# A change to a kernel

A Trainium2 kernel in raw Bass. Each change is traced through the code before it is run; then its result is given, and at the end why.

## The inputs

From the reference program:

~~~python
D_MODEL = 1024
BATCH = 1
SEQ = 1024
DEPTH = 1
HEAD_DIM = 128
ATTN_GROUPS = ((128, 1), (512, 4), (2048, 16))
N_GROUPS = 3
HEADS_PER_GROUP = 4
ATTN_QKV_W = N_GROUPS * HEADS_PER_GROUP * HEAD_DIM
ATTN_OUT = HEADS_PER_GROUP * HEAD_DIM
CONV_CH = 512
CONV_WIDTH = 31
N_MEM = 256
N_XHEADS = 4
XATTN_W = N_XHEADS * HEAD_DIM
N_BRANCH = 3
D_FF = 2816
FFN_CONV_WIDTH = 3
N_BUCKETS = 32
MAX_DISTANCE = 2048
N_REL_HEADS = N_GROUPS * HEADS_PER_GROUP
RMS_EPS = 1e-6
LN_EPS = 1e-5
N_IN = 3 * ATTN_QKV_W + 2 * CONV_CH + XATTN_W + N_BRANCH * D_MODEL
IN_SPLITS = (ATTN_QKV_W, 2 * ATTN_QKV_W, 3 * ATTN_QKV_W,
             3 * ATTN_QKV_W + CONV_CH, 3 * ATTN_QKV_W + 2 * CONV_CH,
             3 * ATTN_QKV_W + 2 * CONV_CH + XATTN_W)
kernel_name = "hybrid_gated_dilated_conformer_block"
_drawn_inputs = setup_inputs
def setup_inputs(seed: int = 0) -> dict:
    key = jax.random.key(seed)
    ks = iter(jax.random.split(key, 32))
    nrm = lambda shape, scale: scale * jax.random.normal(next(ks), shape, jnp.float32)
    L = DEPTH
    return {
        "x": nrm((BATCH, SEQ, D_MODEL), 1.0),
        "mem": nrm((BATCH, N_MEM, D_MODEL), 1.0),
        "rel_bias_table": nrm((N_BUCKETS, N_REL_HEADS), 0.2),
        "attn_norm_w": 1.0 + nrm((L, D_MODEL), 0.02),
        "w_in": nrm((L, D_MODEL, N_IN), D_MODEL ** -0.5),
        "b_gate": nrm((L, N_BRANCH * D_MODEL), 0.02),
        "q_norm_w": 1.0 + nrm((L, N_GROUPS, HEAD_DIM), 0.02),
        "k_norm_w": 1.0 + nrm((L, N_GROUPS, HEAD_DIM), 0.02),
        "w_attn_o": nrm((L, ATTN_OUT, D_MODEL), ATTN_OUT ** -0.5),
        "conv_dw_w": nrm((L, CONV_WIDTH, CONV_CH), CONV_WIDTH ** -0.5),
        "conv_dw_b": nrm((L, CONV_CH), 0.02),
        "conv_ln_w": 1.0 + nrm((L, CONV_CH), 0.02),
        "conv_ln_b": nrm((L, CONV_CH), 0.02),
        "w_conv_o": nrm((L, CONV_CH, D_MODEL), CONV_CH ** -0.5),
        "mem_norm_w": 1.0 + nrm((L, D_MODEL), 0.02),
        "w_mem_kv": nrm((L, D_MODEL, 2 * XATTN_W), D_MODEL ** -0.5),
        "xq_norm_w": 1.0 + nrm((L, HEAD_DIM), 0.02),
        "xk_norm_w": 1.0 + nrm((L, HEAD_DIM), 0.02),
        "w_cross_o": nrm((L, XATTN_W, D_MODEL), XATTN_W ** -0.5),
        "w_out": nrm((L, D_MODEL, D_MODEL), D_MODEL ** -0.5),
        "ffn_norm_w": 1.0 + nrm((L, D_MODEL), 0.02),
        "w_up": nrm((L, D_MODEL, 2 * D_FF), D_MODEL ** -0.5),
        "ffn_conv_w": nrm((L, FFN_CONV_WIDTH, 2 * D_FF), FFN_CONV_WIDTH ** -0.5),
        "ffn_conv_b": nrm((L, 2 * D_FF), 0.02),
        "w_down": nrm((L, D_FF, D_MODEL), D_FF ** -0.5),
    }
def setup_inputs(seed=0):
    import zlib
    import numpy as np
    out = dict(_drawn_inputs(seed))
    spreads = {}
    factors = {'rel_bias_table': 4.21,
     'attn_norm_w': 6.904,
     'b_gate': 8.0,
     'q_norm_w': 8.0,
     'k_norm_w': 8.0,
     'conv_dw_b': 22.068,
     'conv_ln_w': 33.485,
     'conv_ln_b': 35.491,
     'mem_norm_w': 8.0,
     'xq_norm_w': 8.0,
     'xk_norm_w': 8.0,
     'ffn_norm_w': 15.25,
     'ffn_conv_b': 15.006}
    for name, (base, spread) in spreads.items():
        noise = np.random.default_rng([zlib.crc32(name.encode()), seed]).standard_normal(out[name].shape)
        drawn = base * np.exp(spread * noise) if base else spread * noise
        out[name] = __import__('jax').numpy.asarray(drawn.astype(out[name].dtype))
    for name, factor in factors.items():
        out[name] = (out[name] * factor).astype(out[name].dtype)
    return out
~~~

## The kernel

This version passes the check below. Parts that the changes do not touch are left out, as marked.

~~~python
import math
from contextlib import ExitStack
import numpy as np
import concourse.bass as bass
from concourse import mybir
F32 = mybir.dt.float32
F32R = mybir.dt.float32r
ALU = mybir.AluOpType
ACT = mybir.ActivationFunctionType
AX = mybir.AxisListType
P = 128
S = 1024
D = 1024
NT = S // P
KT = D // P
CW = 512
# ... lines 17 to 24 left out
FT = CONV_CH // P
# ... lines 26 to 28 left out
NU = D_FF // P
# ... lines 30 to 44 left out
V_DW_B = V_XK + 1
# ... lines 46 to 85 left out
def build(nc, x, mem, rel_bias_table, attn_norm_w, w_in, b_gate, q_norm_w, k_norm_w, w_attn_o, conv_dw_w,
# ... lines 87 to 93 left out
    with ctx:
        bottom = (nc.sbuf_base + 63) // 64 * 64
        def at(name, offset, shape, dt=F32):
            return nc.alloc_sbuf_tensor_at(name, [P] + shape, dt, offset=bottom + offset)
        slot_bytes = CW * 4
        stage = at("stage", 0, [RING, CW])
        whi = at("whi", RING * slot_bytes, [RING, CW], F32R)
        wlo = at("wlo", 2 * RING * slot_bytes, [RING, CW], F32R)
        ACTS = 3 * RING * slot_bytes
        act_hi = at("act_hi", ACTS, [KT, S], F32R)
        act_lo = at("act_lo", ACTS + KT * S * 4, [KT, S], F32R)
        SMALL = ACTS + 2 * KT * S * 4
# ... lines 106 to 119 left out
        FREE = (STATS + 536 + 511) // 512 * 512
# ... lines 121 to 124 left out
        group_out = [nc.dram_tensor(f"group_out{g}", (S, NH * HD + 2 * NH), F32).ap() for g in range(NG)]
        h_dram = nc.dram_tensor("h_scratch", (S, D), F32).ap()
# ... lines 127 to 129 left out
        w_hi = sem("w_hi")
# ... lines 131 to 141 left out
        def split_lo(dve, turn, pos):
            dve.wait_ge(w_hi, RING * turn + pos + 1)
            nc.vector.tensor_tensor(wlo[:, pos, :], stage[:, pos, :], whi[:, pos, :].bitcast(F32),
                              ALU.subtract).then_inc(w_lo[pos % 2], 1)
# ... lines 146 to 163 left out
        for b, gate in enumerate((2, 1, 0)):
# ... lines 165 to 181 left out
        def token_gemm(pe, index, turn, lhs, first, last, between=None):
            if index >= 2:
                pe.wait_ge(gemm_freed, index - 1)
            for k in range(KT):
# ... lines 186 to 190 left out
                elif k == KT - 1:
# ... lines 192 to 194 left out
        def wait_gemm(eng, index):
# ... lines 196 to 201 left out
            elif chunk == BASE_GLU // RING:
# ... lines 203 to 227 left out
        class Rows:
            def __init__(self, before, rows, junk, tiles, batch, wcol, hi, lo, stat=0, banks=lambda b: (4, 5, 6, 7)):
                self.rows, self.junk, self.tiles, self.batch, self.wcol = rows, junk, tiles, batch, wcol
                self.hi, self.lo, self.stat, self.banks = hi, lo, stat, banks
# ... lines 232 to 243 left out
        def rows_pool(pool, r, b):
            s = slice(r.stat + b * r.batch, r.stat + (b + 1) * r.batch)
            pool.wait_ge(row_ss, r.tile0 + (b + 1) * r.batch)
            nc.gpsimd.tensor_scalar(row_meansq[:, s], row_sumsq[:, s], 1.0 / D, RMS_EPS, ALU.mult,
                                    ALU.add).then_inc(row_ms, 1)
# ... lines 249 to 266 left out
        def rows_parts(r, b, which):
            for k in which:
# ... lines 269 to 271 left out
                yield n, w, psum[:, r.bank(b, k), 0:r.batch * P], r.hi[:, k, cols], r.lo[:, k, cols]
        def rows_act_hi(act, r, b, which=range(KT)):
            for n, w, src, hi, _ in rows_parts(r, b, which):
                act.wait_ge(row_tr, n + 1)
                nc.scalar.activation(hi, src, ACT.Copy, scale=w).then_inc(row_hi, 1)
        def rows_dve_lo(dve, r, b, which=range(KT)):
            for n, w, src, hi, lo in rows_parts(r, b, which):
                dve.wait_ge(row_hi, n + 1)
                nc.vector.scalar_tensor_tensor(lo, src, w, hi.bitcast(F32), ALU.mult,
                                               ALU.subtract).then_inc(row_lo, 1)
# ... lines 282 to 296 left out
        new_kv = [at("new_" + name, FREE + 74752 + i * 4096, shape, F32R) for i, (name, shape) in enumerate(MEM_KV)]
# ... lines 298 to 365 left out
        def norm_dve_sum(dve, n, sq):
            dve.wait_ge(hn_sq, n + 1)
            nc.vector.tensor_reduce(sumsq[:, 0:NH], sq[:].rearrange("p (h d) -> p h d", h=NH), AX.X,
                                    ALU.add).then_inc(hn_ss, 1)
        def norm_pool(pool, n):
            pool.wait_ge(hn_ss, n + 1)
            nc.gpsimd.tensor_scalar(meansq[:, 0:NH], sumsq[:, 0:NH], 1.0 / HD, RMS_EPS, ALU.mult,
                                    ALU.add).then_inc(hn_ms, 1)
# ... lines 374 to 392 left out
        def norm_act_hi(act, n, wcol, hi, free=None):
# ... lines 394 to 396 left out
            nc.scalar.activation(hi, bank2_heads, ACT.Copy, scale=vecs[:, wcol:wcol + 1]).then_inc(hn_hi, 1)
        def norm_dve_lo(dve, n, wcol, hi, lo):
            dve.wait_ge(hn_hi, n + 1)
            nc.vector.scalar_tensor_tensor(lo, bank2_heads, vecs[:, wcol:wcol + 1], hi.bitcast(F32), ALU.mult,
                                           ALU.subtract).then_inc(hn_lo, 1)
        def values_hi(act, n, index, hi):
            wait_gemm(act, index)
            nc.scalar.copy(hi, psum[:, index % 2, :]).then_inc(v_hi_done, 1)
        def values_lo(dve, n, index, hi, lo):
            dve.wait_ge(v_hi_done, n + 1)
            nc.vector.tensor_tensor(lo, psum[:, index % 2, :], hi.bitcast(F32), ALU.subtract).then_inc(gemm_freed, 1)
# ... lines 408 to 531 left out
        off = FREE
        kT = [at("k_hi", off, [NH, S], F32R), at("k_lo", off + 16384, [NH, S], F32R)]
        vT = [at("v_hi", off + 32768, [NT, CW], F32R), at("v_lo", off + 49152, [NT, CW], F32R)]
        bact = [at("bact_hi", FREE, [FT, S], F32R), at("bact_lo", FREE + 16384, [FT, S], F32R)]
        mkT = [at("mk_hi", FREE + 32768, [NH, N_MEM], F32R), at("mk_lo", FREE + 36864, [NH, N_MEM], F32R)]
        mv = [at("mv_hi", FREE + 40960, [MT, CW], F32R), at("mv_lo", FREE + 45056, [MT, CW], F32R)]
        off += 65536
        sq = at("sq", off, [CW])
        qn = at("qn", off + 2048, [CW])
        qT = [at("q_hi", off + 4096, [NH, P], F32R), at("q_lo", off + 6144, [NH, P], F32R)]
        sc = at("sc", off + 8192, [NH, 2 * P])
        hankel = at("hankel", off + 8192, [NH, 2 * P])
        pt = [at("pt_hi", off + 12288, [2 * NH * P], F32R), at("pt_lo", off + 16384, [2 * NH * P], F32R)]
        bias = at("bias", off + 20480, [NH, 2 * P])
        ob = at("ob", off + 24576, [2, CW])
        merged = at("merged", FREE + 32768, [KT, S])
# ... lines 548 to 550 left out
        X_ROWS = FREE + 65536 + FT * (S + 32) * 4 + 2 * S * 4
        x_sq = at("x_sq", X_ROWS, [CW])
        x_qn = at("x_qn", X_ROWS + 2048, [CW])
        glu_sig = at("glu_sig", FREE, [FT, S])
# ... lines 555 to 600 left out
        def feature_half(pe, bank, slots, acts, f, half, first, last, done, between=None):
            for k, s in enumerate(slots):
# ... lines 603 to 611 left out
                elif half == 1 and k == len(slots) - 1:
# ... lines 613 to 615 left out
        def wait_feature(eng, done, n):
# ... lines 617 to 619 left out
            elif chunk == 0:
# ... lines 621 to 625 left out
        def gate_features(pe, before, slots, step=None, start=0):
            for f in range(start, 4):
# ... lines 628 to 630 left out
                for half in range(2):
                    feature_half(pe, n % 2 * 2, slots, act_pair, f, half, f == 0 and half == 0,
                                 f == 3 and half == 1, gate_done,
                                 step and (lambda k, base=(2 * f + half) * KT: step(base + k)))
# ... lines 635 to 643 left out
        u = at("u", FREE + 65536, [FT, S + 32])
        acc = at("acc", FREE + 65536 + FT * (S + 32) * 4, [S])
# ... lines 646 to 651 left out
        acc_odd = at("acc_odd", FREE + 65536 + FT * (S + 32) * 4 + 4096, [S])
        conv_taps = [[(f, tap) for tap in reversed(range(CONV_W))] for f in range(FT)]
        def in_turn(a, b):
            return [step for pair in zip(a, b) for step in pair]
# ... lines 656 to 663 left out
        def conv_step(dve, n):
            f, tap = conv_list[n]
            w, total, src = conv_weight(f, tap), conv_sum[f], u[:, f, tap:tap + S]
            if tap < CONV_W - 1 and (f, tap + 1) in conv_list:
                dve.wait_ge(conv_done, conv_list.index((f, tap + 1)) + 1)
            if tap == CONV_W - 1:
# ... lines 670 to 675 left out
                step = nc.vector.tensor_scalar(total, src, w, vecs[:, V_DW_B + f:V_DW_B + f + 1], ALU.mult, ALU.add)
            else:
                step = nc.vector.scalar_tensor_tensor(u[:, f, 0:S] if tap == 0 else total, src, w, total,
                                                      ALU.mult, ALU.add)
            step.then_inc(conv_done, 1)
        conv_steps = iter(range(N_CONV))
        def conv(dve, count):
            for _, n in zip(range(count), conv_steps):
# ... lines 684 to 850 left out
        def tiles_dve(dve, part, free_time):
            first, end = part[0], part[-1] + 1
            for i in range(first, end + 4):
# ... lines 854 to 876 left out
                if tl:
# ... lines 878 to 881 left out
                    if tl.kind == "Q":
# ... lines 883 to 887 left out
                        nc.vector.tensor_tensor(src, heads_scores[:, :, 0:tl.width], bias[:, :, 2 * P - tl.width:],
                                                ALU.add).then_inc(s_read, 1)
# ... lines 890 to 896 left out
                if tl:
                    c = NH * tl.width
                    dve.wait_ge(pt_hi_done, tl.a + 1)
                    nc.vector.tensor_tensor(tl.pt[1][:, 0:c], banks(5)[:, 0:c], tl.pt[0][:, 0:c].bitcast(F32),
                                            ALU.subtract).then_inc(pt_lo_done, 1)
# ... lines 902 to 906 left out
                if tl:
                    dve.wait_ge(b_hi, tl.t + 1)
                    nc.vector.tensor_tensor(bact_tile(1, tl.t), bank_channels(7), bact_tile(0, tl.t).bitcast(F32),
                                            ALU.subtract).then_inc(b_lo, 1)
# ... lines 911 to 945 left out
        def glu_stage():
# ... lines 947 to 967 left out
            def vector(dve):
# ... lines 969 to 971 left out
                for f in range(4):
# ... lines 973 to 976 left out
                    nc.vector.tensor_tensor(u[:, f, PAD:PAD + S], banks(4 + f % 2 * 2), glu_sig[:, f, :],
# ... lines 978 to 1004 left out
        gbuf = at("gbuf", FREE + 65536, [4, S])
        off = FREE + 65536 + FT * (S + 32) * 4
        nrm = at("nrm", off, [CW])
        swz = at("swz", off + 2048, [2, FT, P])
        grp = at("grp", FREE + 65536 + 16384, [2, NG, CW])
        gstat = at("gstat", FREE + 65536 + 3 * S * 4, [NG, NT, 2 * NH])
        c_low, c_total, c_recip = (at(name, FREE + 65536 + 3 * S * 4 + 768 + i * 128, [NT, NH])
                                   for i, name in enumerate(("c_low", "c_total", "c_recip")))
        c_shift, c_exp, c_le, c_f = (at(name, FREE + 65536 + 3 * S * 4 + 1152 + i * 384, [NG, NT, NH])
                                     for i, name in enumerate(("c_shift", "c_exp", "c_le", "c_f")))
# ... lines 1015 to 1050 left out
        def channels_norm_dve(dve, q):
# ... lines 1052 to 1057 left out
            if q >= 2:
                t = q - 2
                dve.wait_ge(b_hi, NT + t + 1)
                nc.vector.tensor_tensor(bact_tile(1, t), swz[:, t % 2], bact_tile(0, t).bitcast(F32),
                                        ALU.subtract).then_inc(b_lo, 1)
            if q < NT:
# ... lines 1064 to 1066 left out
                nc.vector.tensor_scalar(nrm[:], psum[:, 4 + q % 2, :], m[:, 0:1], m[:, 3:4], ALU.subtract,
                                        ALU.mult).then_inc(ln_normed, 1)
        def channels_norm_pool(pool, q):
            if q < NT:
                m = moments[:, q % 2, :]
                pool.wait_ge(ln_aggr, q + 1)
                nc.gpsimd.tensor_scalar(m[:, 2:3], m[:, 1:2], 1.0, LN_EPS, ALU.mult, ALU.add).then_inc(ln_eps, 1)
# ... lines 1074 to 1103 left out
        def group_weights_dve(dve):
            def chained(ins, n):
                ins.then_inc(cmb_step, 1)
# ... lines 1107 to 1113 left out
            for g in range(NG):
                last = nc.vector.tensor_tensor(c_shift[:, g], c_low[:], neg[:, g], ALU.subtract)
# ... lines 1116 to 1120 left out
            chained(nc.vector.tensor_tensor(c_total[:], c_le[:, 0], c_le[:, 1], ALU.add), 4)
            chained(nc.vector.tensor_tensor(c_total[:], c_total[:], c_le[:, 2], ALU.add), 5)
# ... lines 1123 to 1126 left out
        def groups_mean_dve(dve, q):
# ... lines 1128 to 1130 left out
            if q < NT:
                dve.wait_ge(cmb_first, q + 1)
                mean = grp[:, q % 2, 0, :]
                for g in (1, 2):
                    if g == 2:
                        dve.wait_ge(cmb_part, q + 1)
                    for h in range(NH):
                        cols = slice(h * HD, (h + 1) * HD)
                        last = nc.vector.scalar_tensor_tensor(mean[:, cols], grp[:, q % 2, g, cols],
                                                              c_f[:, g, q, h:h + 1], mean[:, cols], ALU.mult, ALU.add)
                    last.then_inc(cmb_part if g == 1 else cmb_done, 1)
            if 1 <= q <= NT:
                t = q - 1
                dve.wait_ge(b_hi, 2 * NT + t + 1)
                nc.vector.tensor_tensor(bact_tile(1, t), bank_channels(4 + t % 2), bact_tile(0, t).bitcast(F32),
                                        ALU.subtract).then_inc(b_lo, 1)
# ... lines 1147 to 1188 left out
        def merged_lo(dve, ks):
            for k in ks:
                dve.wait_ge(m_hi, k + 1)
                nc.vector.tensor_tensor(act_lo[:, k, :], merged[:, k, :], act_hi[:, k, :].bitcast(F32),
                                        ALU.subtract).then_inc(m_lo, 1)
# ... lines 1194 to 1198 left out
        def branch_stage(b, gate):
# ... lines 1200 to 1204 left out
            def quarters(a):
                return a.rearrange("p (a c) -> p a c", c=S // 4)
# ... lines 1207 to 1230 left out
            def gate_sigmoid(act, f):
# ... lines 1232 to 1235 left out
                elif b == 0 and f < 4:
# ... lines 1237 to 1267 left out
            def gpsimd(pool):
                for q in range(NT):
                    prep_pool(pool, q)
                if b == 2:
                    for f in POOL_SUMS:
                        pool.wait_ge(prod_done, before + f + 1)
                        nc.gpsimd.tensor_tensor(merged[:, f, :], merged[:, f, :], gbuf[:, f % 4, :],
                                                ALU.add).then_inc(sum_done, 1)
            def branch_product(dve, f):
# ... lines 1277 to 1280 left out
                if b >= 1 and not (b == 2 and f in POOL_SUMS):
# ... lines 1282 to 1284 left out
                    nc.vector.tensor_tensor(quarters(merged[:, f, :]), quarters(merged[:, f, :]), sig_at(f),
                                            ALU.add).then_inc(sum_done, 1)
            def vector(dve):
                for q in range(PREP_STEPS):
                    prep_dve(dve, q)
                if b == 0:
                    conv(dve, CONV_GATES[0])
                split_range(dve, split_lo, 8, 16)
                for f in range(0, 4):
                    if f == 3:
                        split_range(dve, split_lo, 16, 20)
                    branch_product(dve, f)
                    if b == 0:
                        conv(dve, CONV_VALUES)
                if b == 0:
                    conv(dve, CONV_GATES[1])
                split_range(dve, split_lo, 20, 28)
                for f in range(4, KT):
                    if f == KT - 1:
                        if b == 0:
                            conv(dve, N_CONV)
                        split_range(dve, split_lo, 28, 31)
                    branch_product(dve, f)
                    if f == KT - 1:
                        if b == 2:
                            merged_lo(dve, [KT - 2])
                        split_range(dve, split_lo, 31, 32)
                    if b == 0 and f < KT - 1:
                        conv(dve, CONV_VALUES)
                    if b == 2:
                        merged_lo(dve, range(2 * f - 8, 2 * f - 6) if f < KT - 1 else [KT - 1])
            return sync, tensor, scalar, gpsimd, vector
        h_rows = at("h_rows", FREE, [NT, D])
        H_BATCH = 2
        HB = H_BATCH * P
        h_batches = range(NT // H_BATCH)
        res_loaded = [[sem(f"res_loaded{j}{b}") for b in h_batches] for j in range(2)]
        h_stored = [sem(f"h_stored{b}") for b in h_batches]
        turn_o = BASE_WOUT // RING
        io = 2 * MT + N_TILES
        hr = Rows(xr, h_rows, banks(4), NT, H_BATCH, V_FFN_NORM, act_hi, act_lo)
        T_DOWN = BASE_DOWN // RING
# ... lines 1327 to 1344 stand in the diff
        g_buf = [at(f"g_buf{par}", FREE + 8192 + par * 4096, [S]) for par in range(2)]
        value = at("value", FREE + 16384, [S])
        s1, q1, q2 = (at(name, FREE + 24576 + i * 2048, [CW]) for i, name in enumerate(("s1", "q1", "q2")))
        gated_dram = nc.dram_tensor("gated_scratch", (NU * P, S), F32).ap()
        BANK_A, BANK_B, BANK_E = (0, 4), (1, 5), (2, 3)
        H_LAST_BANKS = (2, 3, 6, 7)
        h_last = [sem("h_last_act"), sem("h_last_dve")]
        h_raw = sem("h_raw")
        t_sum = sem("t_sum")
        t_hi = sem("t_hi")
        t_lo = sem("t_lo")
        up_p = {i: sem(f"up_p{i}") for i in range(1, 8)}
        up_hi = {i: sem(f"up_hi{i}") for i in range(1, 8)}
        up_lo = {i: sem(f"up_lo{i}") for i in range(1, 8)}
        up_sum = sem("up_sum")
        raw_loaded = [sem("raw_loaded_even"), sem("raw_loaded_odd")]
        s1_done = sem("s1_done")
        q1_done = sem("q1_done")
        q2_done = sem("q2_done")
        c11_done = sem("c11_done")
        c12_done = sem("c12_done")
        c21_done = sem("c21_done")
        c22_done = sem("c22_done")
        base_g = sem("base_g")
        base_v = sem("base_v")
        tap_g = sem("tap_g")
        tap_v = sem("tap_v")
        silu_done = sem("silu_done")
        gated_done = sem("gated_done")
        gated_stored = [sem("gated_stored_even"), sem("gated_stored_odd")]
        gated_loaded = [sem("gated_loaded_even"), sem("gated_loaded_odd")]
        wait_met = sem("wait_met")
        def met(act):
            act.sem_inc(wait_met, 1)
        def h_pe_bank(pe, b, k):
            n = b * KT + k
            if n >= 4:
                pe.wait_ge(h_raw, n - 3)
# ... lines 1383 to 1407 left out
        def h_act_hi(act, which):
            for n in which:
# ... lines 1410 to 1412 left out
                else:
                    for part in h_last:
                        act.wait_ge(part, HALF_K)
                nc.scalar.copy(act_hi[:, k, h_cols(b)], xt[b][:, k, :]).then_inc(row_hi, 1)
        def h_dve_lo(dve, which):
            for n in which:
                b, k = H_PARTS[n]
                dve.wait_ge(row_hi, hr.bank0 + n + 1)
                nc.vector.tensor_tensor(act_lo[:, k, h_cols(b)], xt[b][:, k, :], act_hi[:, k, h_cols(b)].bitcast(F32),
                                        ALU.subtract).then_inc(row_lo, 1)
# ... lines 1423 to 1433 left out
        def t_dve_sum(dve, i, q):
            near, far = xt[q], xt[q + 2]
            if i == 1:
                if q == 0:
                    dve.wait_ge(h_raw, 3 * KT)
                else:
                    for part in h_last:
                        dve.wait_ge(part, HALF_K)
                a, b = far[:, K1, :], near[:, K1, :]
            elif i == 2:
                dve.wait_ge(t_sum, T_SUMS.index((1, q)) + 1)
                a, b = far[:, K2, :], t_raw(1, q)
            elif i == 3:
                a, b = far[:, K2, :], far[:, K1, :]
            else:
                dve.wait_ge(t_sum, T_SUMS.index((2, q)) + 1)
                a, b = xt[q][:, K2, :], t_raw(2, q)
            nc.vector.tensor_tensor(t_raw(i, q), a, b, ALU.subtract).then_inc(t_sum, 1)
        def t_act_hi(act, which):
            for i, q in which:
                act.wait_ge(t_sum, T_SUMS.index((i, q)) + 1)
                if i in (3, 4):
                    act.wait_ge(w_freed, BASE_DOWN)
                nc.scalar.copy(t_half(i, 0, q), t_raw(i, q)).then_inc(t_hi, 1)
        def t_dve_lo(dve, which):
            for i, q in which:
                dve.wait_ge(t_hi, T_HALVES.index((i, q)) + 1)
                nc.vector.tensor_tensor(t_half(i, 1, q), t_raw(i, q), t_half(i, 0, q).bitcast(F32),
                                        ALU.subtract).then_inc(t_lo, 1)
        def up_param(base, kind, U):
            col = base + kind * NU + U
            return vecs[:, bass.ds(col, 1)]
        up_cols = w_up.rearrange("(k p) (h c) -> p h k c", p=P, h=2)
        def up_load(sp, U, par):
            if not (isinstance(U, int) and U < 2):
                sp.wait_ge(up_lo[4], U - 1)
            if isinstance(U, int) and U == 2:
                for i in (1, 2):
                    sp.wait_ge(up_p[i], 2)
            for kind in range(2):
                sp.dma_start(u_raw[par][:, kind], up_cols[:, kind, :, bass.ds(U * P, P)]).then_inc(raw_loaded[par], 16)
        S_OF = {5: 0, 6: 1, 7: 2, 3: 3}
        def up_block(par, i):
# ... lines 1477 to 1483 stand in the diff
            first = isinstance(U, int) and U == 0
            if i in S_OF:
                act.wait_ge(up_sum, 4 * U + S_OF[i] + 1)
            else:
                act.wait_ge(raw_loaded[par], 32 * half_U + 32)
            if ahead:
                for n in range(1, 8):
                    act.wait_ge(up_lo[n], 1)
            elif not first:
                act.wait_ge(up_p[i], U)
            nc.scalar.copy(up_slot(i, 0, ahead), up_source(par, i)).then_inc(up_hi[i], 1)
        def up_dve_lo(dve, U, par, i, ahead=False):
            dve.wait_ge(up_hi[i], U + 1)
            nc.vector.tensor_tensor(up_slot(i, 1, ahead), up_source(par, i), up_slot(i, 0, ahead).bitcast(F32),
                                    ALU.subtract).then_inc(up_lo[i], 1)
        def up_dve_sum(dve, U, half_U, par, s):
            value_low = u_raw[par][:, 0, K1, :]
            if not (isinstance(U, int) and U == 0):
                dve.wait_ge(up_lo[(5, 6, 7, 3)[s]], U)
                if s < 2:
# ... lines 1504 to 1518 stand in the diff
            act.wait_ge(up_p[1], U + 1)
            if not first:
                act.wait_ge(c11_done, U)
            nc.scalar.copy(s1[:], psum[:, BANK_A[par], :]).then_inc(s1_done, 1)
        def up_q1(act, U, par):
            first = isinstance(U, int) and U == 0
            act.wait_ge(up_p[6], U + 1)
            if not first:
                act.wait_ge(c21_done, U)
            nc.scalar.copy(q1[:], psum[:, BANK_A[par], :]).then_inc(q1_done, 1)
        def up_q2(act, U, par):
            first = isinstance(U, int) and U == 0
            act.wait_ge(up_p[5], U + 1)
            if not first:
                act.wait_ge(c22_done, U)
            nc.scalar.copy(q2[:], psum[:, BANK_A[par], :]).then_inc(q2_done, 1)
        def up_c12(act, U, par):
            act.wait_ge(up_p[3], U + 1)
            nc.scalar.copy(yg[:, N2], psum[:, BANK_A[par], :]).then_inc(c12_done, 1)
        def up_c11(dve, U, par):
            dve.wait_ge(up_p[2], U + 1)
            dve.wait_ge(s1_done, U + 1)
            if not (isinstance(U, int) and U == 0):
                dve.wait_ge(tap_g, 2 * U)
            nc.vector.tensor_tensor(yg[:, N1], psum[:, BANK_B[par], :], s1[:], ALU.add).then_inc(c11_done, 1)
        def up_c22(dve, U, par):
            dve.wait_ge(up_p[7], U + 1)
            dve.wait_ge(q2_done, U + 1)
            if not (isinstance(U, int) and U == 0):
                dve.wait_ge(tap_v, 2 * U)
            nc.vector.tensor_tensor(yv[:, N2], psum[:, BANK_E[par], :], q2[:], ALU.add).then_inc(c22_done, 1)
        def up_c21(dve, U, par):
            dve.wait_ge(up_p[4], U + 1)
            nc.vector.tensor_tensor(yv[:, N1], psum[:, BANK_E[par], :], q1[:], ALU.add).then_inc(c21_done, 1)
        def up_base(act, kind, U, half_U, par):
            if kind:
                act.wait_ge(c11_done, U + 1)
                act.wait_ge(c12_done, U + 1)
# ... lines 1557 to 1566 left out
        def up_taps(dve, kind, U, par):
# ... lines 1568 to 1570 left out
            nc.vector.scalar_tensor_tensor(dst[:, 1:], src[:, 0:S - 1], up_param(V_FW + 2 * NU, kind, U), dst[:, 1:],
                                           ALU.mult, ALU.add).then_inc(tap, 1)
            dve.wait_ge(tap, 2 * U + 1)
            nc.vector.scalar_tensor_tensor(dst[:, 2:], src[:, 0:S - 2], up_param(V_FW, kind, U), dst[:, 2:],
                                           ALU.mult, ALU.add).then_inc(tap, 1)
# ... lines 1576 to 1579 left out
        def up_product(dve, U, par):
            dve.wait_ge(silu_done, U + 1)
            dve.wait_ge(tap_v, 2 * U + 2)
            nc.vector.scalar_tensor_tensor(g_buf[par][:], value[:], up_param(V_FB, 0, U), g_buf[par][:], ALU.add,
# ... lines 1584 to 1587 left out
        def up_mul(pe, U, par, i, ahead=False, between=None):
            pe.wait_ge(up_lo[i], U + 1)
            bank = (BANK_B if i == 2 else BANK_E if i in (7, 4) else BANK_A)[par]
            for k in range(HALF_K):
                mm = three(pe, psum[:, bank, :], [up_slot(i, part, ahead)[:, k, :] for part in range(2)],
                           [half[:, k, :] for half in moving[i]], k == 0 and i in (1, 2, 7), k == HALF_K - 1)
                if k == HALF_K - 1:
                    mm.then_inc(up_p[i], 1)
                if between:
                    between(k)
        def up_pe_1(pe, U, par, ahead=False, between=None):
# ... lines 1599 to 1601 left out
        def up_pe_2(pe, U, par, ahead=False, between=None):
# ... lines 1603 to 1615 left out
        def up_pe_3(pe, U, par):
            pe.wait_ge(q2_done, U + 1)
            up_mul(pe, U, par, 3)
        def up_pe_4(pe, U, par):
            pe.wait_ge(c22_done, U + 1)
            up_mul(pe, U, par, 4)
        def w_out_stage():
            def sync(sp):
                wait_feature(sp, val_done, 3 + 3 * KT)
                for j in range(2):
                    for b in h_batches:
                        rows, cols = slice(b * H_BATCH, (b + 1) * H_BATCH), slice(j * CW, (j + 1) * CW)
                        sp.dma_start(h_rows[:, rows, cols], x.rearrange("(t p) d -> p t d", p=P)[:, rows, cols]
                                     ).then_inc(res_loaded[j][b], 16)
                sp.wait_ge(m_lo, KT)
                up_load(sp, 0, 0)
                load_turns(sp, turn_o + 1, turn_o + 2)
                up_load(sp, 1, 1)
            def tensor(pe):
                pe.wait_ge(sig_done, 4 + 3 * KT)
                for j in range(2):
                    for t in range(NT):
                        tile = act_tile(slice(t * P, (t + 1) * P))
                        between = None
                        if j == 0 and t == 0:
                            def lhs(k, tile=tile):
                                pe.wait_ge(m_lo, k + 1)
                                return tile(k)
                        else:
                            lhs = tile
                        if j == 1 and t in (4, 5):
                            b = t - 4
                            pe.wait_ge(row_scaled, hr.tile0 + (b + 1) * H_BATCH)
                            between = lambda k: h_pe_bank(pe, b, k)
                        if j == 1 and t == 7:
                            def between(k):
                                if k == 0:
                                    pe.wait_ge(row_scaled, hr.tile0 + 3 * H_BATCH)
# ... lines 1654 to 1664 stand in the diff
                    if t == NT - 1:
                        h_act_raw(act, 2)
# ... lines 1667 to 1672 stand in the diff
                h_act_hi(act, [4])
            def gpsimd(pool):
                for b in h_batches:
                    rows_pool(pool, hr, b)
            def vector(dve):
# ... lines 1678 to 1694 stand in the diff
                            splits_dve(dve, turn_o + 1)
                        n = io + j * NT + t
                        cols = slice(j * CW, (j + 1) * CW)
                        wait_gemm(dve, n)
                        if t % H_BATCH == 0:
# ... lines 1700 to 1706 stand in the diff
                            scale((2, 3, 5).index(t))
                t_dve_sum(dve, 1, 0)
                t_dve_sum(dve, 2, 0)
                scale(3)
                t_dve_sum(dve, 3, 0)
# ... lines 1712 to 1721 stand in the diff
        gs_lo_done = sem("gs_lo_done")
        hres_loaded = sem("hres_loaded")
        down_done = sem("down_done")
        out_ready = sem("out_ready")
        out_stored = sem("out_stored")
        LO0, FREED0 = 4 * T_DOWN, BASE_DOWN
        N_LATE = NU - FIRST_K
        def down_split(act, half_m, pos, k, n):
            act.wait_ge(w_freed, 2 * half_m + (pos - 1 + FREED0))
            if n == 0:
                act.wait_ge(gated_loaded[pos], 16 * half_m + 16)
            met(act)
            nc.scalar.copy(gs[0][pos][:], gated[:, k, :]).then_inc(gs_hi_done, 1)
            act.wait_ge(w_loaded[pos], 16 * half_m + 16 * (T_DOWN + 1))
            nc.scalar.copy(d_hi[:, pos, :], d_stage[:, pos, :]).then_inc(w_hi, 1)
        def first_split(act, pos):
            act.wait_ge(up_p[7], NU)
            act.wait_ge(gated_loaded[pos], 16)
            nc.scalar.copy(gs[0][pos][:], gated[:, FIRST_K + pos, :]).then_inc(gs_hi_done, 1)
            act.wait_ge(w_loaded[pos], 16 * (T_DOWN + 1))
            nc.scalar.copy(d_hi[:, pos, :], d_stage[:, pos, :]).then_inc(w_hi, 1)
        def down_lows(dve, half_m, pos, k):
            dve.wait_ge(gs_hi_done, 2 * half_m + (pos + 1))
            nc.vector.tensor_tensor(gs[1][pos][:], gated[:, k, :], gs[0][pos][:].bitcast(F32),
                                    ALU.subtract).then_inc(gs_lo_done, 1)
            dve.wait_ge(w_hi, 2 * half_m + (FREED0 + pos + 1))
            nc.vector.tensor_tensor(d_lo[:, pos, :], d_stage[:, pos, :], d_hi[:, pos, :].bitcast(F32),
                                    ALU.subtract).then_inc(w_lo[pos], 1)
        def up_stage():
            LAST = NU - 1
            def sync(sp):
                up_load(sp, 2, 0)
                with sp.Fori(0, NU // 2 - 2) as cc:
                    for par in range(2):
                        up_load(sp, 2 * cc + (3 + par), 1 - par)
                        up_store(sp, 2 * cc + par, par)
                up_load(sp, NU - 1, 1)
                for U in range(NU - 4, NU - 1):
# ... lines 1760 to 1802 left out
            def pair_act(act, U, half_U, half_next, par):
# ... lines 1804 to 1806 left out
                if not start:
                    up_act_hi(act, U, half_U, par, 3)
                    up_act_hi(act, U, half_U, par, 4)
                    if not last:
                        up_act_hi(act, U + 1, half_next, np, 1)
# ... lines 1812 to 1814 left out
                if not last:
                    up_act_hi(act, U + 1, half_next, np, 6)
                    up_act_hi(act, U + 1, half_next, np, 7)
                    if not start:
                        up_act_hi(act, U + 1, half_next, np, 2)
                up_q2(act, U, par)
                if not last:
                    up_act_hi(act, U + 1, half_next, np, 5)
# ... lines 1823 to 1832 left out
                t_act_hi(act, T_HALVES[1:3])
                up_s1(act, 0, 0)
                t_act_hi(act, T_HALVES[3:6])
                h_act_hi(act, [5])
                t_act_hi(act, T_HALVES[6:8])
                for U in range(3):
                    pair_act(act, U, U // 2, (U + 1) // 2, U % 2)
                with act.Fori(1, NU // 2 - 1) as cc:
                    for i in range(2):
                        pair_act(act, 2 * cc + (1 + i), cc + i, cc + 1, 1 - i)
                pair_act(act, LAST, LAST // 2, None, 1)
                up_silu(act, LAST, 1)
            def gpsimd(pool):
                pass
            def pair_dve(dve, U, half_next, par):
                np = 1 - par
                start = isinstance(U, int) and U == 0
                last = isinstance(U, int) and U == LAST
                up_c11(dve, U, par)
                if not last and not start:
                    for n in range(3):
                        up_dve_sum(dve, U + 1, half_next, np, n)
                if not start:
                    up_dve_lo(dve, U, par, 3)
                if not last and not start:
                    up_dve_sum(dve, U + 1, half_next, np, 3)
                if not start:
                    up_dve_lo(dve, U, par, 4)
                    if not last:
                        up_dve_lo(dve, U + 1, np, 1)
                    up_taps(dve, 0, U - 1, np)
                    up_product(dve, U - 1, np)
                if not last:
                    up_dve_lo(dve, U + 1, np, 6)
                    up_dve_lo(dve, U + 1, np, 7)
                up_c22(dve, U, par)
                if not last:
                    if not start:
# ... lines 1871 to 1876 stand in the diff
                up_c21(dve, U, par)
            def vector(dve):
                for k in (2, 3, 6, 7):
                    h_last_dve(dve, k)
                t_dve_sum(dve, 1, 1)
                t_dve_sum(dve, 2, 1)
                t_dve_lo(dve, T_HALVES[0:1])
                t_dve_sum(dve, 3, 1)
                t_dve_lo(dve, T_HALVES[1:2])
                t_dve_lo(dve, T_HALVES[3:5])
                t_dve_lo(dve, T_HALVES[2:3])
                t_dve_lo(dve, T_HALVES[5:6])
                h_dve_lo(dve, [4, 5])
                t_dve_sum(dve, 4, 0)
                t_dve_sum(dve, 4, 1)
                t_dve_lo(dve, T_HALVES[6:8])
                dve.wait_ge(t_lo, len(T_LOWS))
                for U in range(3):
                    pair_dve(dve, U, (U + 1) // 2, U % 2)
                with dve.Fori(1, NU // 2 - 1) as cc:
                    for i in range(2):
                        pair_dve(dve, 2 * cc + (1 + i), cc + 1, 1 - i)
                pair_dve(dve, LAST, None, 1)
                up_taps(dve, 0, LAST, 1)
                up_product(dve, LAST, 1)
            return sync, tensor, scalar, gpsimd, vector
        def down_stage():
            def piece_k(i):
                return i + FIRST_K if i < N_LATE else i - N_LATE
            def sync(sp):
                def load_piece(m, pos, k, n, first=False):
                    if not first:
                        sp.wait_ge(w_lo[pos], m + LO0)
                    sp.dma_start(d_stage[:, pos, :], w_down[bass.ds(k * P, P), n * CW:(n + 1) * CW]
                                 ).then_inc(w_loaded[pos], 16)
                def load_gated(i):
                    k = piece_k(i)
                    if i >= 2:
# ... lines 1915 to 1925 left out
                sp.wait_ge(up_p[6], NU)
                for pos in range(2):
                    load_piece(0, pos, piece_k(pos), 0, True)
                sp.wait_ge(up_p[4], NU)
# ... lines 1930 to 1950 left out
            def tensor(pe):
                def piece_products(half_m, pos, start, stop, n):
# ... lines 1953 to 1955 left out
                    for t in (0, 1, 2, 6, 7, 5, 4, 3) if first else range(NT):
# ... lines 1957 to 1965 left out
                        mm = three(pe, psum[:, t, :], (gs[0][pos][:, tok], gs[1][pos][:, tok]),
                                   (d_hi[:, pos, :], d_lo[:, pos, :]), start, stop)
# ... lines 1968 to 1994 left out
            def vector(dve):
                def finish_columns(n):
                    dve.wait_ge(hres_loaded, 16 * NT)
                    for t in range(NT):
# ... lines 1999 to 2003 left out
                        nc.vector.tensor_tensor(cols, psum[:, t, :], cols, ALU.add).then_inc(out_ready, 1)
# ... lines 2005 to 2022 left out
        stages = [memory_stage(), attention_stage(), glu_stage(), cross_stage()] + [branch_stage(b, gate) for b, gate in enumerate((2, 1, 0))]
        stages += [w_out_stage(), up_stage(), down_stage()]
        with nc.Block() as block:
            @block.sync
            def _(sp):
                for sync, _, _, _, _ in stages:
                    sync(sp)
            @block.tensor
            def _(pe):
                for _, tensor, _, _, _ in stages:
                    tensor(pe)
            @block.scalar
            def _(act):
                for _, _, scalar, _, _ in stages:
                    scalar(act)
            @block.gpsimd
            def _(pool):
                for _, _, _, gpsimd, _ in stages:
                    gpsimd(pool)
            @block.vector
            def _(dve):
                for _, _, _, _, vector in stages:
# ... lines 2045 to 2048 left out
def kernel(**inputs):
# ... lines 2050 to 2061 left out
    result = nc.dram_tensor("out_0", (1, S, D), _mybir.dt.float32, kind="ExternalOutput").ap()
# ... lines 2063 to 2065 left out
~~~

## The check

Each version is built for the chip and then run in the instruction-level simulator with its race detector on. The run must end, and the outputs must be finite and agree with the reference within bounds. A version can fail by a data race, a semaphore race, a deadlock, NaN or inf, wrong values, a read of memory that it has not written, or a refusal by the build. The simulator fills memory that was never written with NaN and refuses most reads of bytes that still belong to an earlier tile.

## Change 1, to the kernel above

~~~diff
--- before.py
+++ after.py
@@ -1327,18 +1327,20 @@
         HALF_K = KT // 2
         xt = [at(f"xt{b}", FREE + off, [KT, HB]) for b, off in enumerate((86016, 0, 8192, 16384))]
         T_BYTES = HALF_K * CW * 4
-        t2, t3, t4 = ([at(f"t{n}_{part}", (2 * i + j) * T_BYTES, [HALF_K, CW], F32R)
-                       for j, part in enumerate(("hi", "lo"))] for i, n in enumerate((2, 3, 4)))
+        U_W = FREE + 32768
+        t2, t3, t4 = ([at(f"t{n}_{part}", off + j * T_BYTES, [HALF_K, CW], F32R)
+                       for j, part in enumerate(("hi", "lo"))]
+                      for n, off in ((2, U_W + 36864), (3, 2 * T_BYTES), (4, 4 * T_BYTES)))
         t1_raw = at("t1_raw", ACTS + KT * S * 4, [KT, S])
         K1, K2 = slice(0, HALF_K), slice(HALF_K, KT)
         N1, N2 = slice(0, CW), slice(CW, S)
         b11, t1, b21, b22 = ([act_hi[:, k, n], act_lo[:, k, n]] for k, n in ((K1, N1), (K1, N2), (K2, N1), (K2, N2)))
         moving = {1: b11, 2: b21, 3: b22, 4: t4, 5: t1, 6: t2, 7: t3}
-        U_W = FREE + 32768
         u_raw = [at(f"u_raw{par}", U_W + par * 8192, [2, KT, P]) for par in range(2)]
-        u_hi = at("u_hi", U_W + 16384, [7, HALF_K, P], F32R)
-        u_lo = at("u_lo", U_W + 16384 + 14336, [7, HALF_K, P], F32R)
-        u_sums = at("u_sums", U_W + 45056, [4, HALF_K, P])
+        u_hi = at("u_hi", 0, [7, HALF_K, P], F32R)
+        u_lo = at("u_lo", U_W + 16384, [7, HALF_K, P], F32R)
+        u_sums = [at(f"u_sum{i}", off, [HALF_K, P]) for i, off in
+                  enumerate((U_W + 30720, U_W + 32768, U_W + 34816, 14336))]
         u_next = [at("u_next_hi", U_W, [2, HALF_K, P], F32R), at("u_next_lo", U_W + 4096, [2, HALF_K, P], F32R)]
         yg = at("yg", FREE, [S])
         yv = at("yv", FREE + 4096, [S])
@@ -1477,7 +1479,7 @@
             kind, k = {1: (1, K1), 2: (1, K2), 4: (0, K2)}[i]
             return u_raw[par][:, kind, k, :]
         def up_source(par, i):
-            return u_sums[:, S_OF[i]] if i in S_OF else up_block(par, i)
+            return u_sums[S_OF[i]][:] if i in S_OF else up_block(par, i)
         def up_slot(i, part, ahead=False):
             return u_next[part][:, i - 1] if ahead else (u_hi, u_lo)[part][:, i - 1]
         def up_act_hi(act, U, half_U, par, i, ahead=False):
@@ -1504,15 +1506,15 @@
                     dve.wait_ge(up_sum, 4 * U + (-2 if s == 0 else 0))
             if s == 0:
                 dve.wait_ge(raw_loaded[par], 32 * half_U + 32)
-                ins = nc.vector.tensor_tensor(u_sums[:, 0], value_low, up_block(par, 4), ALU.add)
+                ins = nc.vector.tensor_tensor(u_sums[0][:], value_low, up_block(par, 4), ALU.add)
             elif s == 1:
                 dve.wait_ge(up_sum, 4 * U + 1)
-                ins = nc.vector.tensor_tensor(u_sums[:, 1], u_sums[:, 0], up_block(par, 1), ALU.subtract)
+                ins = nc.vector.tensor_tensor(u_sums[1][:], u_sums[0][:], up_block(par, 1), ALU.subtract)
             elif s == 2:
-                ins = nc.vector.tensor_tensor(u_sums[:, 2], up_block(par, 1), value_low, ALU.subtract)
+                ins = nc.vector.tensor_tensor(u_sums[2][:], up_block(par, 1), value_low, ALU.subtract)
             else:
                 dve.wait_ge(up_sum, 4 * U + 2)
-                ins = nc.vector.tensor_tensor(u_sums[:, 3], up_block(par, 2), u_sums[:, 1], ALU.subtract)
+                ins = nc.vector.tensor_tensor(u_sums[3][:], up_block(par, 2), u_sums[1][:], ALU.subtract)
             ins.then_inc(up_sum, 1)
         def up_s1(act, U, par):
             first = isinstance(U, int) and U == 0
@@ -1654,11 +1656,7 @@
                                 h_pe_bank(pe, 2, k)
                         token_gemm(pe, io + j * NT + t, turn_o + j, lhs, t == 0, t == NT - 1, between)
             def scalar(act):
-                for i in (1, 2, 6, 7, 5, 3, 4):
-                    up_act_hi(act, 0, 0, 0, i)
                 splits_act(act, turn_o + 1)
-                for i in (1, 2):
-                    up_act_hi(act, 1, 0, 1, i, True)
                 for t in range(NT):
                     if t in (4, 5):
                         h_act_raw(act, t - 4)
@@ -1667,6 +1665,12 @@
                     act.wait_ge(gemm_freed, io + NT + t + 1)
                     act.dma_start(h_dram[t * P:(t + 1) * P, :], h_rows[:, t, :]).then_inc(h_stored[t // H_BATCH], 16)
                     rows_act_squares(act, hr, [t], lambda e, t: None)
+                    if t in (1, 2):
+                        for i in ((1, 2, 6), (7, 5, 3, 4))[t - 1]:
+                            up_act_hi(act, 0, 0, 0, i)
+                    if t == 3:
+                        for i in (1, 2):
+                            up_act_hi(act, 1, 0, 1, i, True)
                     if t in (4, 5):
                         h_act_hi(act, range(2 * t - 8, 2 * t - 6))
                 t_act_hi(act, T_HALVES[0:1])
@@ -1678,17 +1682,16 @@
                 def scale(b):
                     dve.wait_ge(h_stored[b], 16 * H_BATCH)
                     rows_dve_scale(dve, hr, b)
-                def first_pairs(step):
-                    if step in (2, 3):
-                        for s in (0, 1) if step == 2 else (2, 3):
-                            up_dve_sum(dve, 0, 0, 0, s)
-                    elif step in (4, 5, 6, 7):
-                        for i in ((1, 2), (6, 7), (5, 3), (4,))[step - 4]:
+                def first_pairs(t):
+                    if t in (0, 6):
+                        for n in range(4):
+                            up_dve_sum(dve, t // 6, 0, t // 6, n)
+                    if t in (1, 2):
+                        for i in ((1, 2, 6), (7, 5, 3, 4))[t - 1]:
                             up_dve_lo(dve, 0, 0, i)
-                    elif step in (NT, NT + 1):
-                        up_dve_lo(dve, 1, 1, step - NT + 1, True)
-                        for s in (0, 1) if step == NT else (2, 3):
-                            up_dve_sum(dve, 1, 0, 1, s)
+                    if t == 3:
+                        for i in (1, 2):
+                            up_dve_lo(dve, 1, 1, i, True)
                 for j in range(2):
                     for t in range(NT):
                         if t == NT - 1 and j == 0:
@@ -1700,7 +1703,8 @@
                             dve.wait_ge(res_loaded[j][t // H_BATCH], 16)
                         nc.vector.tensor_tensor(h_rows[:, t, cols], psum[:, n % 2, :], h_rows[:, t, cols],
                                                 ALU.add).then_inc(gemm_freed, 1)
-                        first_pairs(NT * j + t)
+                        if j == 1:
+                            first_pairs(t)
                         if j == 1 and t in (4, 5):
                             h_dve_lo(dve, range(2 * t - 8, 2 * t - 6))
                         if j == 1 and t in (2, 3, 5):
@@ -1712,10 +1716,10 @@
             return sync, tensor, scalar, gpsimd, vector
         FIRST_K = 8
         gated = at("gated", FREE, [NU, S])
-        d_stage = at("d_stage", 0, [2, CW])
-        d_hi = at("d_hi", 2 * slot_bytes, [2, CW], F32R)
+        d_stage = at("d_stage", FREE + 90112, [2, CW])
+        d_hi = at("d_hi", 0, [2, CW], F32R)
         d_lo = at("d_lo", 4 * slot_bytes, [2, CW], F32R)
-        gs = [[at(f"gs_{part}{pos}", (6 + 4 * i + 2 * pos) * slot_bytes, [S], F32R) for pos in range(2)]
+        gs = [[at(f"gs_{part}{pos}", (8 + 4 * i + 2 * pos) * slot_bytes, [S], F32R) for pos in range(2)]
               for i, part in enumerate(("hi", "lo"))]
         h_res = at("h_res", ACTS + S * 4, [NT, D])
         gs_hi_done = sem("gs_hi_done")
@@ -1871,6 +1875,7 @@
                         up_dve_lo(dve, U + 1, np, 2)
                     up_dve_lo(dve, U + 1, np, 5)
                 else:
+                    dve.wait_ge(up_p[5], NU)
                     for pos in range(2):
                         down_lows(dve, 0, pos, FIRST_K + pos)
                 up_taps(dve, 1, U, par)
~~~

### Trace

1. The hunks in order.
- Allocation: `t2` moves from 0 to `U_W + 36864`; `t3` and `t4` get offsets `2 * T_BYTES` and `4 * T_BYTES`. `u_hi` moves to 0, `u_lo` to `U_W + 16384`. `u_sums` becomes four buffers at `U_W` + 30720, 32768, 34816 and absolute 14336.
- `up_source`, `up_dve_sum`: list indexing of the sums.
- `w_out_stage.scalar`: the unit 0 high splits and the ahead splits of unit 1 move from before the loops to j=1, t=1, 2, 3.
- `w_out_stage.vector`: `first_pairs` runs only at j=1: sums at t=0 and 6, lows at t=1, 2, 3.
- Down buffers: `d_stage` to `FREE + 90112`, `d_hi` to 0, `gs` from slot 8; `d_lo` stays.
- `pair_dve`, last unit: new `dve.wait_ge(up_p[5], NU)` before `down_lows`.

2. Byte map. CW*4 gives `slot_bytes` = 2048. `LO0 = 4 * T_DOWN` with `w_lo[pos % 2]` fits RING = 8, so stage is 0..16384, whi 16384..32768, wlo 32768..49152. T_BYTES is 8192. New low area: u_hi 7*4*128*4 = 14336 bytes at 0..14336, sum 3 at 14336..16384, t3 16384..32768, t4 32768..49152. These are the same t3 and t4 bytes as before. Relative to FREE: u_raw 32768..49152, u_lo 49152..63488, sums 0 to 2 63488..69632, t2 69632..86016, xt[0] 86016..94208. Nothing overlaps by accident. `h_rows` ends at FREE+32768. `u_next` covers u_raw[0], as before.

3. Does u_hi overwrite weights still being split? Stage holds turn_o+1 during j=0. The first u_hi write is at j=1, t=1, after `act.wait_ge(gemm_freed, io + NT + t + 1)`. That count comes from the Vector add at j=1, t=1, which follows the j=1 gemms, and those consume every wlo slot of turn_o+1. Each wlo slot is made by `split_lo`, the last reader of its stage slot. `load_turns(sp, turn_o + 1, turn_o + 2)` is the last stage load of this stage. Closed.

4. Sum 3 lies on stage slot 7 and is written earlier, at j=1, t=0. `wait_gemm(dve, n)` with n = io+8 precedes it, so the full first product of turn_o+1 is complete, and slot 7's high and low splits with it. Closed by that wait.

5. Old contents near FREE+49152..86016 include merged (to 65536), gbuf (to 81920) and part of grp and swz. Splits and sums are later than `raw_loaded`, whose load follows `sp.wait_ge(m_lo, KT)`, so the merged reads are finished. The gbuf reads feed the sums ahead of `merged_lo`. The first t2 write sits at the end of the scalar code, far later.

6. Unit 0 handshake. Vector t=0: four sums, up_sum = 4 after `raw_loaded[0]` >= 32. Scalar t=1: i = 1, 2 wait on raw_loaded; i = 6 waits up_sum >= 2. Vector t=1 waits up_hi[1], [2], [6] >= 1. Scalar t=2: i = 7 waits 3, i = 5 waits 1, i = 3 waits 4, i = 4 waits on raw. Vector t=2 takes 7, 5, 3, 4 in the same order. No wait points forward.

7. Scalar t=3, ahead: waits up_lo[1..7] >= 1, all supplied by Vector t=1 and t=2. It writes u_next over u_raw[0]. The sums that read u_raw[0] were finished before `up_hi[3]` (up_sum >= 4). Vector t=3 waits up_hi[1], up_hi[2] >= 2. Closed.

8. Could these waits form a cycle with the h transposes? Vector t=3 waits for Scalar t=3, which needs gemm_freed for t=3 (incremented before `first_pairs`) and the squares of row 3. `scale(0)` at Vector t=2 needs `h_stored[0]` for rows 0 and 1, issued by Scalar at t=0 and 1 ahead of that trip's splits. `scale(1)` at t=3 needs rows 2 and 3, again issued before the splits. TensorE t=4 waits batch 0 scaled (Vector t=2), and Scalar reaches `h_act_raw(act, 0)` after its t=3 splits, which of Vector's lows need only those through t=2. TensorE t=5 needs batch 1 (Vector t=3). No cycle.

9. Unit 1 sums, t=6: s=0 waits up_lo[5] >= 1, up_sum >= 2, raw_loaded[1] >= 32. s=1 waits up_lo[6] >= 1 and up_sum >= 4, then 5. s=2 waits up_lo[7]; s=3 waits up_lo[3] and up_sum >= 6. Every count is reachable, and the old readers of all four buffers are covered. They read u_raw[1], not the reused u_raw[0]. `pair_dve` with U=0 adds no sums (`not last and not start`), so up_sum is 8 before unit 2's. `up_load(sp, 1, 1)` follows a ring load whose slots are already free once `m_lo` reaches KT, so raw_loaded[1] arrives.

10. Steady state: the high split of unit U in slot i waits `up_p[i] >= U`; for U=2, i=1 the product of unit 1 read u_next, and up_p[1] >= 2 also covers unit 0's read. Reload of u_raw[0] for U=2 waits up_lo[4] >= 1 and up_p[1], up_p[2] >= 2. For par=1, U=3 waits up_lo[4] >= 2. All hold regardless of u_hi's address.

11. End of up, down buffers. d_hi 0..4096 covers u_hi slots of i = 1, 2. d_lo 8192..12288 covers the slots of i = 5, 6. Slots for i = 3, 4 (4096..8192) are untouched. gs: 16384..20480, 20480..24576, 24576..28672, 28672..32768, exactly t3, used by i = 7. Products 3 and 4 may still run; they read u_hi slots 2 and 3, u_lo, b22 and t4, none of which is overwritten.

12. Are those reads finished? `first_split` waits `up_p[7] >= NU` before writing gs and d_hi. The d_hi write also needs products 1 and 2 of the last unit. The exact product order is in omitted lines. Last-unit Vector `up_c11` waits up_p[2] before `up_c22`, and i=7 is a late member of the printed first-unit order (1, 2, 6, 7, 5, 3, 4). The Trainium skill's TensorE page states that matmuls complete in program order, so if 7 is issued after 1 and 2 the single wait covers them. No printed line contradicts that order, though the call is not shown. d_lo needs products 5 and 6: the new `up_p[5] >= NU` comes directly before, and 6 precedes 5 as bank A accumulates q1 before q2.

13. Can the new wait hang? `up_c22` just above it waits q2_done >= NU, and `up_q2` itself waits up_p[5] >= NU. The wait is already met.

14. d_stage at FREE+90112..94208 lies over xt[0]'s second half. It is loaded after `sp.wait_ge(up_p[6], NU)`, long after the last xt reads, since `dve.wait_ge(t_lo, len(T_LOWS))` comes before the first pair. gated is 22*4096 = 90112 bytes and stops exactly at d_stage. No address exceeds the old end at 94208.

15. Late gated loads over t2: k = 17..20, pieces 9..12. Products 6 are finished by then, as earlier pieces must be consumed after `up_p[4] >= NU`. The two first pieces, k = 8 and 9, land in u_raw[0], whose last unit is 20, as before. Pieces over u_lo (k = 12..15) use the same span that old u_hi had, with the same product readers. Exact waits in `load_gated` are omitted.

16. Operands: sums are now [HALF_K, P] tiles, shape 128x4x128, matching `up_block` and `up_slot`. All start at partition 0, fp32, SBUF. The F32R outputs are still written by the same copies and subtractions. Legal.

17. Weighing: no fault appears. The riskiest new access is d_hi and d_lo over u_hi while the last unit is in flight. It closes by `act.wait_ge(up_p[7], NU)` with in-order matmul completion and by `dve.wait_ge(up_p[5], NU)`; the remaining doubt is the omitted product order. The forecast is a pass.

Verdict before the run: it passes the check (chance of passing: 88 in 100).

### Result

The version passed the check. It also gave the right result on a Trainium2 chip.

## Why change 1 passed

A near version failed with a data race:

~~~text
RaceCondition: Single-core race (core 0)
WRITE(gated_158) without proper synchronization with prior op READ(d_stage_159) which is Activation instruction #1147, but this WRITE is only synchronized with Activation instructions through #1146. The current op is SDMA packets on HWDGE queue of SP (qSPDynamicHW) engines 0,1,2,3,4,5,6,7,8,9,10,11,12,13,14,15 (#359 on engine 0).
Prior Instruction I-11219 : ACT TensorCopy wait:S[w_loaded1]>=R[Activation_tmp_11200] out=[dt.float32r@d_hi_160_set+512:[[1024, 128], [1, 512]]] in=[dt.float32@d_stage_159_set+512:[[1024, 128], [1, 512]]]  update:S[w_hi]++1
[cut]
~~~

From that version to this one:

~~~diff
--- before.py
+++ after.py
@@ -1717,5 +1717,5 @@
         FIRST_K = 8
         gated = at("gated", FREE, [NU, S])
-        d_stage = at("d_stage", U_W + 36864, [2, CW])
+        d_stage = at("d_stage", FREE + 90112, [2, CW])
         d_hi = at("d_hi", 0, [2, CW], F32R)
         d_lo = at("d_lo", 4 * slot_bytes, [2, CW], F32R)
~~~

The easiest place to break was the new home of `d_stage`. `gated = at("gated", FREE, [NU, S])` has 22 rows of 4096 bytes and ends at FREE+90112. `d_stage = at("d_stage", FREE + 90112, [2, CW])` starts on that byte, so no load of `gated` can touch weights waiting to be split.

The near version put it at `U_W + 36864`, which is FREE+69632..73728: exactly row 17 of `gated`. Its message names a WRITE to `gated` against an ACT read of `d_stage` at `+512`, the pos 1 half, by the copy into `d_hi` that waits on `w_loaded1`. By `piece_k`, row 17 is piece 9, likely the load concerned. That load was synchronized with Activation only through #1146, while the read is #1147. The only differing line is the address, so disjoint bytes removed the conflict and no wait was added.

The new bytes were the second half of `xt[0]`, FREE+90112..94208. Their last readers finish before `dve.wait_ge(t_lo, len(T_LOWS))` and the first pair, and the first load follows `sp.wait_ge(up_p[6], NU)`. The rule comes from the code's byte ranges and the message: storage that stays live while `gated` fills must lie outside all its rows, or a wait must order the overlapping row's load after the storage's last read.

The trace in hindsight. The forecast was right. Step 14 decided it: `gated` ends exactly where `d_stage` begins. One number in it is false: "No address exceeds the old end at 94208". `x_qn` at `X_ROWS + 2048` already ends at FREE+94720; the conclusion stands, since the new end is FREE+94208. Step 17 ranked `d_hi` and `d_lo` as riskiest, while the near run shows that `d_stage` was the fragile placement. Step 12 guessed the product order and step 15 left the waits of `load_gated` open, both on left-out lines; the clean race check settles them for the simulator, and the correct chip run agrees without proving order.

To carry over. When a change moves a staging buffer that is still read while a large tile is filled row by row, compute the tile's full byte range and check that the buffer lies outside all its rows, or find the wait that orders the overlapping row's load after the buffer's last read.
